# A change to a kernel

A Trainium2 kernel in raw Bass. Each change is traced through the code before it is run; then its result is given, and at the end why.

## The inputs

From the reference program:

~~~python
D_MODEL = 2048
BATCH = 1
SEQ = 256
DEPTH = 1
DEC_BATCH = 8
DEC_SEQ = 8
PAST_LEN = 2048
PAGE_SIZE = 128
HG_HEADS = 8
HG_DK = 128
HG_DV = 128
HG_WIDTH = HG_HEADS * HG_DV
HG_CHUNK = 64
DA_HEADS = 8
DA_DH = 64
DA_DV = 2 * DA_DH
DA_WIDTH = DA_HEADS * DA_DV
N_BUCKETS = 32
REL_MAX_DISTANCE = 128
Q_BLOCK = 128
D_FF = ((8 * D_MODEL // 3 + 255) // 256) * 256
RMS_EPS = 1e-6
NEG_INF = -1e30
_IN_SIZES = (HG_HEADS * HG_DK, HG_HEADS * HG_DK, HG_WIDTH, HG_WIDTH,
             2 * DA_HEADS * DA_DH, 2 * DA_HEADS * DA_DH, DA_WIDTH, D_MODEL, D_MODEL)
IN_SPLIT_POINTS = tuple(int(s) for s in np.cumsum(_IN_SIZES)[:-1])
N_IN = int(sum(_IN_SIZES))
kernel_name = 'hgrn2_diffattn_gated_hybrid_step'
_drawn_inputs = setup_inputs
def setup_inputs(seed: int = 0) -> dict:
    key = jax.random.key(seed)
    ks = jax.random.split(key, 26)
    n_pages = PAST_LEN // PAGE_SIZE
    n_used = DEC_BATCH * n_pages
    n_pool = n_used + max(1, n_used // 4)
    f32 = jnp.float32
    def nrm(k, shape, scale):
        return jax.random.normal(k, shape, f32) * scale
    def gain(k, shape):
        return 1.0 + 0.02 * jax.random.normal(k, shape, f32)
    page_table = jax.random.permutation(ks[5], n_pool)[:n_used].reshape(DEC_BATCH, n_pages).astype(jnp.int32)
    return {
        'x_prompt': nrm(ks[0], (BATCH, SEQ, D_MODEL), 1.0),
        'x_sample': nrm(ks[1], (DEC_BATCH, DEC_SEQ, D_MODEL), 1.0),
        'cache_k': nrm(ks[2], (DEPTH, n_pool, PAGE_SIZE, 2 * DA_HEADS, DA_DH), 1.0),
        'cache_v': nrm(ks[3], (DEPTH, n_pool, PAGE_SIZE, DA_HEADS, DA_DV), 1.0),
        'state_hgrn': nrm(ks[4], (DEPTH, DEC_BATCH, HG_HEADS, HG_DK, HG_DV), 0.5),
        'page_table': page_table,
        'norm_mix_pre': gain(ks[6], (DEPTH, D_MODEL)),
        'norm_mix_post': gain(ks[7], (DEPTH, D_MODEL)),
        'norm_ffn_pre': gain(ks[8], (DEPTH, D_MODEL)),
        'norm_ffn_post': gain(ks[9], (DEPTH, D_MODEL)),
        'w_in': nrm(ks[10], (DEPTH, D_MODEL, N_IN), D_MODEL ** -0.5),
        'hg_lb_logits': nrm(ks[11], (DEPTH + 1, HG_HEADS * HG_DK), 0.1),
        'hg_norm_w': gain(ks[12], (DEPTH, HG_DV)),
        'da_lambda_q1': nrm(ks[13], (DEPTH, DA_DH), 0.1),
        'da_lambda_k1': nrm(ks[14], (DEPTH, DA_DH), 0.1),
        'da_lambda_q2': nrm(ks[15], (DEPTH, DA_DH), 0.1),
        'da_lambda_k2': nrm(ks[16], (DEPTH, DA_DH), 0.1),
        'da_subln_w': gain(ks[17], (DEPTH, DA_DV)),
        'rel_bias_table': nrm(ks[18], (N_BUCKETS, 2 * DA_HEADS), 0.5),
        'w_branch_hg': nrm(ks[19], (DEPTH, HG_WIDTH, D_MODEL), HG_WIDTH ** -0.5),
        'w_branch_da': nrm(ks[20], (DEPTH, DA_WIDTH, D_MODEL), DA_WIDTH ** -0.5),
        'w_out': nrm(ks[21], (DEPTH, D_MODEL, D_MODEL), D_MODEL ** -0.5),
        'w_ffn_up': nrm(ks[22], (DEPTH, D_MODEL, 2 * D_FF), D_MODEL ** -0.5),
        'w_ffn_down': nrm(ks[23], (DEPTH, D_FF, D_MODEL), D_FF ** -0.5),
    }
def setup_inputs(seed=0):
    import zlib
    import numpy as np
    out = dict(_drawn_inputs(seed))
    spreads = {}
    factors = {'norm_mix_post': 3.429,
     'norm_ffn_pre': 3.44,
     'norm_ffn_post': 4.814,
     'hg_norm_w': 6.201,
     'da_subln_w': 4.38}
    for name, (base, spread) in spreads.items():
        noise = np.random.default_rng([zlib.crc32(name.encode()), seed]).standard_normal(out[name].shape)
        drawn = base * np.exp(spread * noise) if base else spread * noise
        out[name] = jnp.asarray(drawn.astype(out[name].dtype))
    for name, factor in factors.items():
        out[name] = (out[name] * factor).astype(out[name].dtype)
    return out
~~~

## The kernel

This version passes the check below. Parts that the changes do not touch are left out, as marked.

~~~python
from contextlib import ExitStack
import concourse.bass as bass
from concourse import mybir
ALU = mybir.AluOpType
ACT = mybir.ActivationFunctionType
AX_X = mybir.AxisListType.X
F32 = mybir.dt.float32
F32R = mybir.dt.float32r
I32 = mybir.dt.int32
P = 128
D_MODEL, D_FF = 2048, 5632
SEQ, NB, NQ = 256, 8, 8
T = SEQ + NB * NQ
HEADS, MAPS, DH, DV = 8, 16, 64, 128
PAGE, PAGES, POOL = 128, 16, 160
PAST = PAGE * PAGES
# ... lines 17 to 24 left out
RAW, HALVES = 8, 4
# ... lines 26 to 41 left out
        self.use, self.ahead = {}, {}
# ... lines 43 to 68 left out
class Steps:
    def __init__(self, sem, names, lead=0):
        self.sem, self.names, self.lead, self.next = sem, names.split(), lead, 0
    def at(self, rnd, name):
        return len(self.names) * (rnd + self.lead) + self.names.index(name) + 1
    def begin(self):
        self.next = 0
    def done(self, ins, name):
        assert self.names[self.next] == name, (self.names[self.next], name)
        self.next += 1
        ins.then_inc(self.sem, 1)
    def last(self, rnd):
        return self.at(rnd, self.names[-1])
def build(nc, xT, ck, cv, st, pt, w_in, w_hg, w_da, w_out, w_up, w_dn, nrm, hgw, lbl, lamv,
          table, c_ident, c_scan, c_causal, c_own, c_pick, c_hot,
          y_T, k_T, v_T, h_p, h_s):
    with ExitStack() as ctx:
        def sb(name, shape, dt=F32, where=None):
            return (where or ctx).enter_context(nc.sbuf_tensor(name, shape, dt))
# ... lines 88 to 91 left out
        v_rows = nc.dram_tensor("v_rows", (NB * NQ, HEADS, DV), F32, kind="Internal").ap()
# ... lines 93 to 102 left out
        pages = sb("pages", [1, NB * PAGES], I32)
# ... lines 104 to 106 left out
        ps = ctx.enter_context(nc.psum_tensor("ps", [P, 8, 512], F32))
# ... lines 108 to 123 left out
        v_all = sb("v_all", [NB * NQ, HEADS * DV], F32, at_x)
# ... lines 125 to 133 left out
        s0 = sb("s0", [P, NB, DV], F32, at_r)
# ... lines 135 to 148 left out
        state = sb("state", [P, 2, DV], F32, at_r)
        s_mid = sb("s_mid", [P, DV], F32, at_r)
# ... lines 151 to 159 left out
        G = sb("G", [P, T], F32, at_h)
        eG = sb("eG", [P, T], F32, at_h)
        kd = fg
        qg_all = sb("qg_all", [P, 2 * CHUNK + T + CHUNK], F32, at_h)
        q_grown, qg, q_tail = qg_all[:, 0:2 * CHUNK], qg_all[:, 2 * CHUNK:2 * CHUNK + T], qg_all[:, 2 * CHUNK + T:]
        v_tok = sb("v_tok", [P, 2, P], F32, at_h)
        i_tok = sb("i_tok", [P, 3, DV], F32, at_h)
        kd_tok = sb("kd_tok", [P, 3, P], F32, at_h)
        i_own = sb("i_own", [P, 2, DV], F32, at_h)
        s_at = sb("s_at", [P, 2, 3 * P], F32, at_h)
        pd2 = sb("pd2", [P, 3 * P], F32, at_h)
        pd = sb("pd", [P, 3 * P], F32, at_h)
        pdt = pd2.rearrange("p (c k) -> p c k", c=3)
        e_neg = pd2[:, 0:T]
        kg = sb("kg", [P, 3 * P], F32, at_h)
        KG_SMP = 2 * P
        at_h.close()
        at_mix = ExitStack()
# ... lines 178 to 183 stand in the diff
        at_mix.close()
        at_r.close()
        at_in.close()
        at_ring.close()
        sb("raw_kept", [P, RAW, 1024])
        at_branch = ExitStack()
        sb("below_branch", [P, 4, T], F32, at_branch)
        gates = sb("gates", [P, 2, 4, T], F32, at_branch)
        sb("ring_end", [P, 256], F32, at_branch)
        sb("x_hi_kept", [P, KT, T], F32, at_branch)
        s_smp = sb("s_smp", [P, HEADS * NB * NQ], F32, at_branch)
        sb("below_m", [P, 1792], F32, at_branch)
        m_hi = sb("m_hi", [P, KT, T], F32R, at_branch)
        m_lo = sb("m_lo", [P, KT, T], F32R, at_branch)
        br_hi = [x_hi[:, 0:HEADS, :], sb("br_hi1", [P, HEADS, T], F32R, at_branch)]
        br_lo = [x_hi[:, HEADS:, :], sb("br_lo1", [P, HEADS, T], F32R, at_branch)]
        G4 = [gates[:, 0], gates[:, 1], stage[0][:, :, :], stage[1][:, :, :]]
# ... lines 201 to 237 left out
        h_pe = Steps(sem("h_pe"), "vk scores i_t kd_t a ds pd_t o_s0 pv o ds_s", 1)
        h_act = Steps(sem("h_act"), "ef tok lg even eG p i_tok kd_tok pdt i_smp o_att", 1)
        h_vec = Steps(sem("h_vec"), "i_smp fg kin s max nmax G Gd even qk qkd rc rcl pd2 pd aT st1 mid st2 own o s_three s_new", 1)
        passed = sem("passed")
        h_pool = Steps(sem("h_pool"), "stored", 1)
        head_stored = sem("head_stored")
        page_used = sem("page_used")
# ... lines 245 to 252 left out
        v_act = Steps(sem("v_act"), "p0 pn o", 1)
# ... lines 254 to 275 left out
        g_vec = Steps(sem("g_vec"), "p0 s0 p1 s1")
        t_act = Steps(sem("t_act"), "q0 w0 q1 w1 q2 w2 q3 w3 q4 w4 q5 w5 q6 w6 q7 w7")
        t_vec = Steps(sem("t_vec"), "s0 s1 s2 s3 s4 s5 s6")
        y_pe = Steps(sem("y_pe"), "ss rs p0 p1 p2 p3 p4")
# ... lines 280 to 290 left out
        def split_hi(act, r, slot, use, first=False):
# ... lines 292 to 295 left out
        def split_lo(dve, r, slot, q=None):
            half = (slot if q is None else q) % HALVES
            dve.wait_ge(hi_ready, r + 1)
            dve.tensor_tensor(w_lo[half][:, :], raw[slot][:, :],
                              w_hi[half][:, :].bitcast(F32), ALU.subtract).then_inc(lo_ready, 1)
        def first_hi(act, r, slot, use):
            act.wait_ge(raw_landed[slot], 16 * use)
            if not isinstance(r, int) or r >= HALVES:
                act.wait_ge(granule_used, r - HALVES + 1)
            act.activation(w_hi[slot % HALVES][:, :], raw[slot][:, :], ACT.Copy).then_inc(hi_ready, 1)
        def ring_of(r):
            return RING_ROUND if not isinstance(r, int) or 0 < r < LAST else RING_FIRST if r == 0 else RING_LAST
# ... lines 308 to 329 left out
        def products(pe, r, slot, xh, xl, bank, q, nq, free, by_bank=True):
# ... lines 331 to 340 left out
            for m in range(4):
# ... lines 342 to 344 left out
                for c in range(2):
                    first, last = q == 0 and c == 0, q == nq - 1 and c == 1
                    pe.matmul(out, wh[:, c, m, :], paired(xh(c)), start=first, stop=False)
                    pe.matmul(out, wl[:, c, m, :], paired(xh(c)), start=False, stop=False)
                    mm = pe.matmul(out, wh[:, c, m, :], paired(xl(c)), start=False, stop=last)
# ... lines 350 to 352 left out
        def half_products(pe, w, x, bank, first, last):
            for m in range(4):
                for c in range(2):
                    mm = pe.matmul(ps[:, bank + m, 0:T], w.rearrange("p (c m k) -> p c m k", c=2, m=4)[:, c, m, :],
                                   paired(x(c)), start=first and c == 0, stop=last and c == 1)
                if last and bank == 0 and m < 3:
# ... lines 359 to 370 left out
        def in_products(pe, r, q, free, bank=0):
# ... lines 372 to 384 left out
        def last_sums(pe, src, last, bank, at):
            for c in range(2):
                token_sums(pe, c, last, bank, at, start=False, stop=True)
            token_sums(pe, 2, src, bank, at, start=True, stop=False)
            return token_sums(pe, 2, last, bank, at, start=False, stop=True)
# ... lines 390 to 407 left out
        def page_biases(pool, j):
            first, last = slice(32 * j, 32 * j + 16), slice(32 * j + 16, 32 * j + 32)
            for m in range(2):
                row, two = (4 * j + m) * P * BIAS_L, [2 * P * BIAS_L, 2]
                for dst, at, step, n in ((near[last, m, :], P - 1, BIAS_L - 1, NEAR), (near[first, m, 0:PAGE], 0, BIAS_L, PAGE),
                                         (near[first, m, PAGE:], 2 * P, BIAS_L, NQ), (far[first, m, :], 0, BIAS_L, 2),
                                         (far[last, m, :], 0, BIAS_L, 2)):
                    pool.dma_start(dst, bass.AP(bias_rows.tensor, row + at, [two, [step, NQ], [1, n]])).then_inc(mix_landed, 16)
        def head_loads(pool, h):
            pool.wait_ge(h_pe.sem, h_pe.at(h - 1, "scores"))
            pool.wait_ge(h_vec.sem, h_vec.at(h - 1, "nmax"))
# ... lines 419 to 424 left out
        def state_load(pool, h):
            pool.wait_ge(h_vec.sem, h_vec.at(h, "nmax"))
            pool.dma_start(s0[:, :, :], st.rearrange("b h p v -> h p b v")[
                bass.ds(h, 1)].rearrange("a p b v -> (a p) b v")).then_inc(s0_landed, 16)
        def read_set(dve, s, to, stored, bank=0):
# ... lines 430 to 437 left out
        def act_head(act, q, h):
            x = stage[0]
            if q == 1:
                h_act.begin()
                act.wait_ge(set_out, 4 * hg_set(h) + 2)
                act.wait_ge(h_pool.sem, h_pool.last(h - 1))
                h_act.done(act.activation(kin[:, :], x[:, 1, :], ACT.Sigmoid), "ef")
                act.wait_ge(h_pe.sem, h_pe.at(h, "vk"))
                h_act.done(act.activation(v_tok[:, :, :], ps[:, 6, 0:2 * P].rearrange("p (c d) -> p c d", c=2),
                                          ACT.Copy), "tok")
            if q == 2:
                act.wait_ge(h_vec.sem, h_vec.at(h, "kin"))
                h_act.done(act.activation(lg[:, :], fg[:, :], ACT.Ln), "lg")
            if q == 3:
                act.wait_ge(h_vec.sem, h_vec.at(h, "Gd"))
# ... lines 453 to 459 left out
                act.wait_ge(h_vec.sem, h_vec.at(h, "nmax"))
# ... lines 461 to 466 left out
            if q == 4:
                act.wait_ge(h_pe.sem, h_pe.at(h, "i_t"))
                h_act.done(by_token(act, i_tok, 6, 2), "i_tok")
            if q == 5:
                act.wait_ge(h_pe.sem, h_pe.at(h, "kd_t"))
                h_act.done(by_token(act, kd_tok, 4, 3), "kd_tok")
                act.wait_ge(h_pe.sem, h_pe.at(h, "pd_t"))
                h_act.done(act.activation(pdt[:, :, :], ps[:, 4, 0:3 * P].rearrange("p (c d) -> p c d", c=3),
                                          ACT.Copy), "pdt")
                act.wait_ge(h_pe.sem, h_pe.at(h, "o_s0"))
                h_act.done(act.activation(i_tok[:, 2, :], ps[:, 6, 2 * P:3 * P], ACT.Copy), "i_smp")
            if q == 7:
                act.wait_ge(h_pe.sem, h_pe.at(h, "pv"))
                h_act.done(act.activation(o_da[:, bass.ds(h, 1), 0:SEQ].rearrange("p a t -> p (a t)"),
                                          ps[:, 6, 0:SEQ], ACT.Copy), "o_att")
        def by_token(act, dst, bank, blocks):
            return act.activation(dst[:, 0:blocks, :], ps[:, bank, 0:blocks * P].rearrange("p (c d) -> p c d", c=blocks),
                                  ACT.Copy)
        kg_smp = kg[:, KG_SMP:].rearrange("p (j s t) -> p j s t", j=4, s=2)
        def by_chunks(tokens):
# ... lines 487 to 492 stand in the diff
                dve.wait_ge(h_vec.sem, h_vec.at(h, name))
            x = stage[0]
            if q == 1:
                h_vec.begin()
                dve.wait_ge(set_out, 4 * hg_set(h) + 3)
                h_vec.done(dve.tensor_copy(i_smp[:, :, 1, :], by_four(x[:, 2, :])), "i_smp")
                dve.wait_ge(h_act.sem, h_act.at(h, "ef"))
                chain(dve.tensor_scalar(fg[:, :], kin[:, :], omlb[:, bass.ds(h, 1)], lb[:, bass.ds(h, 1)],
                                        ALU.mult, ALU.add), "fg")
                h_vec.done(dve.tensor_scalar(kin[:, :], fg[:, :], -1.0, 1.0, ALU.mult, ALU.add), "kin")
                dve.wait_ge(h_pe.sem, h_pe.at(h, "scores"))
                for m in range(2):
                    close = mb[:, m, :]
                    dve.scalar_tensor_tensor(s_at[:, m, 0:P], ps[:, 4 + m, 0:P], SCALE, close[:, P:2 * P],
                                             ALU.mult, ALU.add)
                    ins = dve.scalar_tensor_tensor(s_at[:, m, P:3 * P], ps[:, 4 + m, P:3 * P], SCALE, close,
                                             ALU.mult, ALU.add)
# ... lines 510 to 514 left out
                h_vec.done(dve.tensor_scalar(nmx[:, :], mx[:, :], -1.0, None, ALU.mult), "nmax")
            if q == 2:
                dve.wait_ge(h_act.sem, h_act.at(h, "lg"))
                chain(dve.tensor_tensor_scan(G[:, :], scan_keep[:, :], lg[:, :], 0.0, ALU.mult, ALU.add), "G")
# ... lines 519 to 522 left out
                h_vec.done(ins, "Gd")
            if q == 3:
# ... lines 525 to 527 left out
                h_vec.done(dve.tensor_tensor(k_pair[:, :, 0, :], by_chunks(kd)[:, :, 0, :], keys[:, :, 0, :],
# ... lines 529 to 535 left out
                dve.wait_ge(h_vec.sem, h_vec.at(h, "even"))
                chain(dve.tensor_tensor(kd[:, 0:SEQ], kd[:, 0:SEQ], kin[:, 0:SEQ], ALU.mult), "qk")
                for c in (0, 2):
                    next_end, now = eG[:, CHUNK * (c + 2) - 1:CHUNK * (c + 2)], slice(CHUNK * c, CHUNK * c + CHUNK)
                    dve.tensor_scalar(kd[:, now], kd[:, now], next_end, None, ALU.mult)
                dve.tensor_scalar(q_tail, qg[:, 3 * CHUNK:SEQ], eG[:, 3 * CHUNK - 1:3 * CHUNK], None, ALU.mult)
                q_smp = qg[:, SEQ:T].rearrange("p (j g t) -> p j g t", g=2, t=NQ)
                q_at = q_pad[:, :, :]
                q_two = bass.AP(q_at.tensor, q_at.offset, [list(q_at.ap[0]), [3 * NQ, 4], [2 * NQ, 2], [1, NQ]])
                h_vec.done(dve.tensor_copy(q_two, q_smp), "qkd")
            if q == 4:
                dve.wait_ge(h_act.sem, h_act.at(h, "p"))
                chain(dve.reciprocal(rc[:, :], sm[:, :]), "rc")
                chain(dve.tensor_scalar(rc[:, 2:4], rc[:, 2:4], neg_lam[:, 0:1], None, ALU.mult), "rcl")
                spans = ((0, P), (P, 3 * P))
                for b, (c0, c1) in enumerate(spans):
                    ins = dve.tensor_scalar(pd2[:, c0:c1], s_at[:, 1, c0:c1], rc[:, 2 + b:3 + b], None, ALU.mult)
                chain(ins, "pd2")
                for b, (c0, c1) in enumerate(spans):
                    ins = dve.scalar_tensor_tensor(pd[:, c0:c1], s_at[:, 0, c0:c1], rc[:, b:b + 1],
                                                   pd2[:, c0:c1], ALU.mult, ALU.add)
                h_vec.done(ins, "pd")
            def new_state(j):
# ... lines 559 to 565 stand in the diff
                dve.sem_inc(passed, 1)
                h_vec.done(dve.copy_predicated(aT[:, :], causal[:, :], ps[:, 5, 0:T]), "aT")
                third, fourth = (eG[:, CHUNK * c + CHUNK - 1:CHUNK * c + CHUNK] for c in (2, 3))
                dve.wait_ge(h_pe.sem, h_pe.at(h, "ds"))
                chain(dve.tensor_copy(state[:, 0, :], ps[:, 4, 0:DV]), "st1")
                chain(dve.tensor_scalar(s_mid[:, :], state[:, 0, :], third, None, ALU.mult), "mid")
                h_vec.done(dve.scalar_tensor_tensor(state[:, 1, :], s_mid[:, :], fourth, ps[:, 4, DV:2 * DV],
                                                    ALU.mult, ALU.add), "st2")
            if q == 6:
                dve.wait_ge(h_act.sem, h_act.at(h, "i_smp"))
                h_vec.done(dve.tensor_tensor(
                    i_own[:, :, :], i_tok[:, 2:3, :].broadcast_to([P, 2, DV]),
                    own[:, :].unsqueeze(2).broadcast_to([P, 2, DV]), ALU.mult), "own")
            if q == 7:
                dve.wait_ge(h_pe.sem, h_pe.at(h, "o"))
                h_vec.done(dve.tensor_copy(o_hg[:, bass.ds(h, 1), :].rearrange("p a t -> p (a t)"),
                                           ps[:, 4, 0:T]), "o")
            if q == 10:
                dve.wait_ge(h_pe.sem, h_pe.at(h, "ds_s"))
# ... lines 585 to 590 stand in the diff
            span = [slice(CHUNK * c, CHUNK * (c + 1)) for c in range(CHUNKS)]
            def to_tokens(src, samples, bank):
                pe.sem_inc(passed, 1)
                for j, tokens in enumerate((src[:, 0:P], src[:, P:SEQ], samples.rearrange("p j s t -> p (j s t)"))):
                    ins = pe.transpose(ps[:, bank, j * P:(j + 1) * P], tokens, ident[:, :])
                return ins
            if q == 0:
                h_pe.begin()
                pe.wait_ge(head_landed, HEAD_LOADS * (h + 1))
                pe.wait_ge(v_vec.sem, v_vec.last(h - 1))
                for j in range(2):
                    ins = pe.transpose(ps[:, 6, j * P:(j + 1) * P], mv[:, j * P:(j + 1) * P], ident[:, :])
                h_pe.done(ins, "vk")
                for m in range(2):
                    own_q, own_k = mq[DH * m:DH * m + DH, :], mk[DH * m:DH * m + DH, :]
                    pe.matmul(ps[:, 4 + m, 0:P], own_q[:, 0:P], own_k[:, 0:P], start=True, stop=True)
                    ins = pe.matmul(ps[:, 4 + m, P:3 * P], own_q[:, P:SEQ], own_k[:, 0:SEQ], start=True, stop=True)
                h_pe.done(ins, "scores")
            if q == 1:
                pe.wait_ge(set_out, 4 * hg_set(h) + 3)
                pe.wait_ge(h_vec.sem, h_vec.at(h, "i_smp"))
                pe.wait_ge(h_act.sem, h_act.at(h, "tok"))
                h_pe.done(to_tokens(x[:, 2, :], i_smp[:, :, :, :], 6), "i_t")
            if q == 3:
                pe.wait_ge(k_act.sem, k_act.at(h, "g0"))
                pe.wait_ge(h_vec.sem, h_vec.at(h, "qkd"))
                h_pe.done(to_tokens(kd, kd_smp[:, :, :, :], 4), "kd_t")
                for b in range(2):
                    even = q_grown[:, CHUNK * b:CHUNK * b + CHUNK]
                    pair = bass.AP(even.tensor, even.offset, [list(even.ap[0]), [(3 + b) * CHUNK, 2], [1, CHUNK]])
                    pe.matmul(ps[:, 5, P * b:P * b + P], kg[:, P * b:P * b + P], pair, start=True, stop=True)
                h_pe.done(pe.matmul(ps[:, 5, SEQ:T], kg[:, KG_SMP:KG_SMP + P], qg[:, SEQ:T], start=True, stop=True), "a")
            if q == 5:
                pe.wait_ge(h_vec.sem, h_vec.at(h, "st2"))
                for j in range(3):
                    ins = pe.transpose(ps[:, 4, j * P:(j + 1) * P], pd[:, j * P:(j + 1) * P], ident[:, :])
                h_pe.done(ins, "pd_t")
                pe.wait_ge(s0_landed, 16 * h + 16)
                pe.sem_inc(passed, 1)
                for g in range(2):
                    for j in range(4):
                        ins = pe.matmul(ps[32 * j:32 * j + 16, 6, 2 * P:3 * P], q_pad[:, j, NQ * g:NQ * g + 16],
                                        s0[:, 2 * j + g, :], start=g == 0, stop=g == 1)
                h_pe.done(ins, "o_s0")
            if q == 7:
# ... lines 636 to 645 stand in the diff
                for k in range(2):
                    ins = pe.matmul(ps[:, 4, k * DV:(k + 1) * DV], kd_tok[:, k, :], i_tok[:, k, :], start=True, stop=True)
                h_pe.done(ins, "ds")
            if q == 5:
                pe.wait_ge(h_act.sem, h_act.at(h, "i_smp"))
                pe.matmul(ps[:, 6, 0:P], v_tok[:, 0, :], pdt[:, 0, :], start=True, stop=True)
                pe.matmul(ps[:, 6, P:2 * P], v_tok[:, 0, :], pdt[:, 1, :], start=True, stop=False)
                h_pe.done(pe.matmul(ps[:, 6, P:2 * P], v_tok[:, 1, :], pdt[:, 2, :], start=False, stop=True), "pv")
                pe.wait_ge(h_vec.sem, h_vec.at(h, "st2"))
                pe.matmul(ps[:, 4, 0:P], i_tok[:, 0, :], aT[:, 0:P], start=True, stop=True)
                pe.matmul(ps[:, 4, P:SEQ], i_tok[:, 1, :], aT[:, P:SEQ], start=True, stop=False)
                third = qg[:, 2 * CHUNK:3 * CHUNK]
                later = bass.AP(third.tensor, third.offset, [list(third.ap[0]), [T - 2 * CHUNK, 2], [1, CHUNK]])
                pe.matmul(ps[:, 4, P:SEQ], state[:, 0, :], later, start=False, stop=True)
                h_pe.done(pe.matmul(ps[:, 4, SEQ:T], i_tok[:, 2, :], aT[:, SEQ:T], start=True, stop=True), "o")
        def store_set(pool, s, at, tile):
            pool.wait_ge(set_out, 4 * s + 4)
            pool.dma_start(uT[bass.ds(tile, 4)].rearrange("c p t -> p c t"), stage[at][:, :, :]).then_inc(u_stored, 16)
        HEAD_STORES = 16 * 2
        def pool_head(pool, h):
            one = bass.ds(h, 1)
            pool.wait_ge(h_vec.sem, h_vec.at(h, "s_new"))
            pool.sem_inc(passed, 1)
# ... lines 669 to 671 left out
        def freed(eng, r, ahead):
# ... lines 673 to 680 left out
            else:
                eng.wait_ge(page_used, PAGES * rnd + q + 1)
        def by_head(t, d, two, one):
            return bass.AP(t.tensor, t.offset + d, [list(t.ap[0]), [two, 4], [one, 2], [1, NQ]])
        def sync_round(sp, r):
            ring, page_of = ring_of(r), {}
            for kind, q in ring.slot:
                slot = ring.slot[kind, q]
                if kind in "KV":
                    if kind == "K":
                        page_of[q] = sp.value_load(pages[0:1, bass.ds(r * PAGES + q, 1)], min_val=0, max_val=POOL - 1)
                    page = page_of[q]
                    src = (ck if kind == "K" else cv)[bass.ds(page, 1)].rearrange("a p n -> (a p) n")
                else:
                    src = (branch_w(0, q) if kind == "D" and isinstance(r, int) and r == LAST
# ... lines 696 to 699 left out
        def act_pages(act, r, what):
            if what == "q":
                k_act.begin()
                v_act.begin()
                act.wait_ge(mix_landed, MIX_LOADS)
                act.activation(q_rows[:, :, 3 * NQ:4 * NQ], q_all[:, :, bass.ds(NQ * r, NQ)], ACT.Copy, scale=SCALE)
                k_act.done(act.activation(k_own[:, :, :], k_all[:, :, bass.ds(NQ * r, NQ)], ACT.Copy), "q")
            elif what in ("g0", "g1"):
                g = int(what[1])
                act.wait_ge(k_pe.sem, k_pe.at(r, f"s{g}"))
                w = 4 * PAGE if g == 0 else 3 * PAGE
                for m in range(2):
                    ins = act.activation(s_all[:, m, g * 4 * PAGE:g * 4 * PAGE + w], ps[:, MAP_BANK[m], 0:w],
                                         ACT.Identity, bias=far[:, m, 0:1])
                k_act.done(ins, what)
            elif what == "p":
                act.wait_ge(k_vec.sem, k_vec.at(r, "nmx"))
                for m in range(2):
                    ins = act.activation(s_all[:, m, :], s_all[:, m, :], ACT.Exp, bias=mxk[:, 5, m:m + 1],
                                         accum_out=l_all[:, 0, m:m + 1])
# ... lines 720 to 726 stand in the diff
            elif what == "rt":
                act.wait_ge(k_pool.sem, k_pool.at(r, "ss"))
                k_act.done(act.activation(n_rs, sq_all[:, 0:T], ACT.Sqrt, scale=1.0 / DV, bias=eps_c[:, 0:1]), "rt")
                k_act.done(act.activation(n_rs2, sq_all[:, T:], ACT.Sqrt, scale=1.0 / DV,
                                          bias=eps_c[:, 0:1]), "rt_da")
            elif what == "silu":
                act.wait_ge(set_out, 4 * hg_set(r) + 4)
                k_act.done(act.activation(n_e[:, :], stage[0][:, 3, :], ACT.Sigmoid), "silu")
            elif what == "p0":
                act.wait_ge(v_pe.sem, v_pe.at(r, "pt"))
                v_act.done(act.activation(p_keys[:, 0:4, :], ps[:, 4, :].rearrange("p (c k) -> p c k", c=4), ACT.Copy), "p0")
            elif what == "pn":
                act.wait_ge(v_pe.sem, v_pe.at(r, "pt"))
                v_act.done(act.activation(p_new[0:NQ, :], ps[0:NQ, 7, 0:P], ACT.Copy), "pn")
            else:
                act.wait_ge(v_pe.sem, v_pe.at(r, "new"))
                v_act.done(act.activation(o_rows[:, :], ps[:, 6, 0:2 * DV], ACT.Copy), "o")
        def vec_pages(dve, r, what):
# ... lines 745 to 749 left out
            if what == "new":
# ... lines 751 to 753 left out
                k_vec.done(dve.tensor_tensor(s_all[:, :, HALF:], ps[:, 4:6, 3 * P:3 * P + NQ], near[:, :, PAGE:], ALU.add), "new")
# ... lines 755 to 760 left out
            elif what == "most":
                dve.wait_ge(k_act.sem, k_act.at(r, "g1"))
                chain(dve.tensor_tensor(s_all[:, :, HALF - PAGE:HALF], ps[:, 5:8:2, 3 * PAGE:], near[:, :, 0:PAGE],
                                        ALU.add), "near")
                chain(dve.tensor_reduce(mxk[:, 1, :], s_all[:, :, 4 * PAGE:], AX_X, ALU.max), "m1")
                chain(dve.tensor_tensor(mxk[:, 2, :], mxk[:, 0, :], mxk[:, 1, :], ALU.max), "mx")
                dve.sem_inc(passed, 1)
# ... lines 768 to 770 left out
            elif what == "differ":
                dve.wait_ge(k_act.sem, k_act.at(r, "p"))
                dve.sem_inc(passed, 1)
                chain(dve.stream_shuffle(l_all[:, 1, :], l_all[:, 0, :], OTHER_HALF), "l")
                chain(dve.tensor_tensor(l_all[:, 2, :], l_all[:, 0, :], l_all[:, 1, :], ALU.add), "sum")
# ... lines 776 to 778 left out
                k_vec.done(dve.scalar_tensor_tensor(s_all[:, 0, :], s_all[:, 0, :], l_all[:, 3, 0:1], s_all[:, 1, :],
                                                    ALU.mult, ALU.add), "pd")
# ... lines 781 to 792 left out
            else:
                dve.wait_ge(v_pe.sem, v_pe.at(r, "ot"))
                v_vec.done(dve.tensor_copy(
                    o_da[:, :, bass.ds(SEQ + NQ * r, NQ)].rearrange("p (j e) q -> p j e q", e=2),
                    by_head(ps[:, 6, 2 * DV:4 * DV], 0, 32, DV + NQ)), "o")
        def new_scores(pe, r):
# ... lines 799 to 801 left out
            pe.sem_inc(passed, 1)
            for e in range(2):
                for j in range(4):
                    for m in range(2):
                        h, own, rows = 2 * j + e, slice(DH * m, DH * m + DH), own_rows(1, e)
# ... lines 807 to 809 left out
        def own_rows(half, e):
            at = 3 * NQ - 2 * NQ * half - NQ * e
            return slice(at, at + 32)
        def scores(pe, r, g):
            for kind, p in BURSTS[g]:
                pe.wait_ge(*landed(r, (kind, p)))
            if g:
                pe.wait_ge(k_act.sem, k_act.at(r, "g0"))
                pe.sem_inc(passed, 1)
            else:
                pe.wait_ge(h_vec.sem, h_vec.at(r, "s"))
                pe.sem_inc(passed, 1)
            for half in range(2):
                at = ring_of(r).slot["K", 8 * half + QUAD * g]
                for e in range(2):
                    for j in range(4):
                        for m in range(2):
                            h, own = 2 * j + e, slice(DH * m, DH * m + DH)
                            ins = pe.matmul(ps[32 * j:32 * j + 32, MAP_BANK[m], :], q_rows[own, h, own_rows(half, e)],
                                            raw_all[own, at:at + QUAD, h * PAGE:(h + 1) * PAGE],
                                            start=half == 0 and e == 0, stop=half == 1 and e == 1)
# ... lines 831 to 850 stand in the diff
                for j in range(4):
                    at = 32 * j + 16 * half
                    ins = pe.matmul(ps[32 * j:32 * j + 16, 6, 0:2 * DV], p_keys[:, p % 8, at:at + 16],
                                    raw[slot][:, 2 * DV * j:2 * DV * (j + 1)], start=p == 0, stop=False)
                ins.then_inc(page_used, 1)
        def new_values(pe, r):
            for j in range(4):
                ins = pe.matmul(ps[32 * j:32 * j + 16, 6, 0:2 * DV], p_new[:, 32 * j + 16:32 * j + 32],
                                v_new[:, 2 * DV * j:2 * DV * (j + 1)], start=False, stop=True)
            v_pe.done(ins, "new")
        def turn_back(pe, r):
            pe.wait_ge(v_act.sem, v_act.at(r, "o"))
            for e in range(2):
                ins = pe.transpose(ps[:, 6, 2 * DV + e * P:2 * DV + (e + 1) * P], o_rows[:, e * DV:(e + 1) * DV],
                                   ident[:, :])
            v_pe.done(ins, "ot")
        def act_gates(act, r):
            act_pages(act, r, "q")
            for q in range(1, 8):
                round_hi(act, r, "A", q)
                act_head(act, q, r)
                if q == 1:
                    act_pages(act, r, "silu")
                if q in (3, 7):
                    act_pages(act, r, f"g{q // 4}")
                if q == 5 and isinstance(r, int):
                    act.wait_ge(granule_used, 8 * FIRST + 16 * r + 3)
                    d_act.done(act.activation(in_halves(br_hi[0][:, 0:6, :]), by_parity(o_hg[:, 0:6, :]), ACT.Copy), "h6")
        def act_round(act, r):
            act_gates(act, r)
            for q in range(8):
                round_hi(act, r, "D", q)
# ... lines 883 to 886 left out
                if q == 4:
                    act_pages(act, r, "p0")
                    act_pages(act, r, "pn")
# ... lines 890 to 893 left out
        def act_last(act):
# ... lines 895 to 902 left out
            act_pages(act, r, "p0")
            act_pages(act, r, "pn")
# ... lines 905 to 908 left out
            for k in (4, 5):
                branch_hi(act, 0, k)
        def vec_gates(dve, r):
            for q in range(1, 8):
                round_lo(dve, r, "A", q)
                if q == 1:
                    vec_pages(dve, r, "new")
                vec_head(dve, q, r)
                if q == 2:
                    vec_pages(dve, r, "silu")
                if q == 4:
                    vec_pages(dve, r, "m0")
                if q == 7:
                    vec_pages(dve, r, "most")
        def vec_round(dve, r):
            vec_gates(dve, r)
            for q in range(8):
# ... lines 926 to 938 stand in the diff
            read_set(dve, hg_set(r + 1), 0, SETS_U + 1)
            vec_pages(dve, r, "o")
        def vec_last(dve):
            r = LAST
            def low(a, b, name):
                d_vec.done(dve.tensor_tensor(in_halves(br_lo[0][:, a:b, :]), by_parity(o_hg[:, a:b, :]),
                                             in_halves(br_hi[0][:, a:b, :].bitcast(F32)), ALU.subtract), name)
            vec_gates(dve, r)
            dve.wait_ge(d_act.sem, d_act.at(0, "h6"))
            dve.wait_ge(granule_used, 8 * FIRST + 16 * r + 7)
            low(0, 6, "l6")
            round_lo(dve, r, "D", 0)
            read_set(dve, gate_set(r), 1, SETS_U + 2 + r)
            round_lo(dve, r, "D", 1)
            vec_head(dve, 10, r)
            vec_pages(dve, r, "differ")
            round_lo(dve, r, "D", 2)
# ... lines 956 to 994 left out
            pe_branch(pe, 0, 0)
            pe_branch(pe, 0, 1)
            turn(pe, r)
            pe_branch(pe, 0, 2)
            values(pe, r, 0)
            pe_branch(pe, 0, 3)
            values(pe, r, 1)
            new_values(pe, r)
            turn_back(pe, r)
        def square_sums(pool, r):
            pool.wait_ge(k_act.sem, k_act.at(r, "sq"))
            pool.sem_inc(passed, 1)
            k_pool.done(pool.partition_all_reduce(sq_all[:, :], n_sq[:, :], channels=P, reduce_op=bass.bass_isa.ReduceOp.add), "ss")
        def pool_round(pool, r):
            state_load(pool, r)
            if not isinstance(r, int):
# ... lines 1011 to 1018 stand in the diff
            pool.memset(v_new[:, :], 0.0).then_inc(v_n_zero, 1)
            pool.wait_ge(v_n_zero, r + 1)
# ... lines 1021 to 1028 stand in the diff
        BLOCKS = D_MODEL // 512
        half = [slice(0, 4), slice(4, 8)]
        def branch_w(i, k):
            return w_granule(w_hg if k < 8 else w_da, k % 4, 2 * i + k // 4 % 2)
        def branch_hi(act, i, k):
            r = R_BRANCH + 16 * i + k
            split_hi(act, r, r % RAW, r_use(r))
        def branch_lo(dve, i, k):
            r = R_BRANCH + 16 * i + k
            split_lo(dve, r, r % RAW)
        def act_gate_in(act, i, b):
            if b == 0:
                b_act.begin()
            act.wait_ge(gate_landed[b], 16 * i + 16)
            b_act.done(act.activation(G4[b], G4[b], ACT.Sigmoid), f"e{b}")
        def act_merged(act, i, e):
            j = 4 * (2 * i + e)
            act.wait_ge(b_vec.sem, b_vec.at(i, f"sum{e}"))
            b_act.done(act.activation(in_halves(m_hi[:, j:j + 4, :]), by_parity(G4[e]), ACT.Copy), f"hi{e}")
        def act_pair(act, i):
            for k in range(8 if i == 0 else 0, 16):
# ... lines 1050 to 1054 left out
                if i == 0 and k == 8:
                    act_gate_in(act, 0, 0)
                    for b in range(2):
                        act.wait_ge(d_vec.sem, d_vec.at(0, "n"))
                        d_act.done(act.activation(in_halves(br_hi[1][:, half[b], :]), by_parity(o_da[:, half[b], :]), ACT.Copy,
# ... lines 1060 to 1066 left out
        def act_samples(act):
# ... lines 1068 to 1072 left out
            d_act.done(act.activation(s_smp.rearrange("p (b t) -> p b t", b=4), ps[:, 0:4, T:T + P], ACT.Sqrt,
                                      scale=1.0 / DV, bias=eps_c[:, 0:1]), "rt")
# ... lines 1075 to 1079 left out
        def vec_merge(dve, i, e):
            vec_gated(dve, i, "yd", e, 12 + 4 * e)
            dve.wait_ge(b_vec.sem, b_vec.at(i, f"yd{e}"))
            b_vec.done(dve.tensor_tensor(G4[e], G4[e], G4[2 + e], ALU.add), f"sum{e}")
# ... lines 1084 to 1108 left out
        def vec_da_low(dve, b):
            dve.wait_ge(d_act.sem, d_act.at(0, f"dh{b}"))
            lo, hi, o = in_halves(br_lo[1][:, half[b], :]), in_halves(br_hi[1][:, half[b], :].bitcast(F32)), by_parity(o_da[:, half[b], :])
# ... lines 1112 to 1148 left out
        def pool_gates(pool, i):
            if i == 0:
                pool.wait_ge(v_vec.sem, v_vec.last(LAST))
# ... lines 1152 to 1167 left out
        def vec_last_out(dve):
            for m in range(3):
                dve.wait_ge(l_act.sem, l_act.at(0, f"q{m}"))
                l_vec.done(dve.tensor_tensor(sq_sum[:, :], sq_sum[:, :], stage[1][:, m, :], ALU.add), f"s{m}")
                dve.wait_ge(l_vec.sem, l_vec.at(0, f"s{m}"))
        def act_set_out(act, s):
            m_act.begin()
            for m in range(4):
                bank_ready(act, SETS_IN + s, m, R_OUT + 8 * s + 8)
                act.sem_inc(passed, 1)
# ... lines 1178 to 1181 left out
            act.sem_inc(passed, 1)
# ... lines 1183 to 1187 left out
        def vec_squares(dve, buf, st, rnd, part, total):
            st.done(dve.tensor_reduce(sq_part[:, :], buf[:, :, :].rearrange("p m t -> p t m"), AX_X, ALU.add), part)
            dve.wait_ge(st.sem, st.at(rnd, part))
            st.done(dve.tensor_tensor(sq_sum[:, :], sq_sum[:, :], sq_part[:, :], ALU.add), total)
# ... lines 1192 to 1207 left out
        def pe_last_set(pe):
# ... lines 1209 to 1212 left out
            for m in range(4):
                for q in qs:
                    wh = w_hi[q % HALVES][:, :].rearrange("p (c m k) -> p c m k", c=2, m=4)
                    wl = w_lo[q % HALVES][:, :].rearrange("p (c m k) -> p c m k", c=2, m=4)
                    for c in range(2):
                        k, last = 2 * q + c, q == 7 and c == 1
                        pe.matmul(ps[:, m, 0:T], wh[:, c, m, :], paired(m_hi[:, k, :]), start=False, stop=False)
                        pe.matmul(ps[:, m, 0:T], wl[:, c, m, :], paired(m_hi[:, k, :]), start=False, stop=False)
                        mm = pe.matmul(ps[:, m, 0:T], wh[:, c, m, :], paired(m_lo[:, k, :]), start=False, stop=last)
# ... lines 1222 to 1240 left out
        def act_hidden(act, j, at=0):
# ... lines 1242 to 1256 left out
        def vec_hidden(dve, j, at=0):
# ... lines 1258 to 1275 left out
        def vec_ffn_squares(dve, part):
            def add(a, b, name):
                e_vec.done(dve.tensor_tensor(squares[:, a[0]:a[1], :], squares[:, a[0]:a[1], :],
                                             squares[:, b[0]:b[1], :], ALU.add), name)
                dve.wait_ge(e_vec.sem, e_vec.at(0, name))
            dve.wait_ge(e_act.sem, e_act.at(0, f"sq{part + 1}"))
            add((0, 4), (4 * part + 4, 4 * part + 8), f"t{part}")
            if part == 2:
                add((0, 2), (2, 4), "t3")
                add((0, 1), (1, 2), "sum")
        def up_half(pe, w, x, q, part, first, last):
            w4 = w.rearrange("p (c m k) -> p c m k", c=2, m=4)
            for m in range(4):
                for c in range(2):
                    mm = pe.matmul(ps[:, 4 * part + m, 0:T], w4[:, c, m, :], paired(x[:, 2 * q + c, :]),
                                   start=first and c == 0, stop=last and c == 1)
# ... lines 1292 to 1308 left out
        def pe_first_hidden(pe):
# ... lines 1310 to 1320 left out
            for i, (q, part) in enumerate(FIRST_UP):
# ... lines 1322 to 1332 left out
                if i == GATE_END:
                    pe.wait_ge(e_vec.sem, e_vec.at(0, "sum"))
                    for e in range(2):
                        own = slice(T // 2 * e, T // 2 * e + T // 2)
# ... lines 1337 to 1392 left out
        def vec_end_sq(dve):
            for m in range(7):
                dve.wait_ge(t_act.sem, t_act.at(0, f"q{m}"))
                t_vec.done(dve.tensor_tensor(sq_sum[:, :], sq_sum[:, :], stage[m // 4][:, m % 4, :], ALU.add), f"s{m}")
# ... lines 1397 to 1423 left out
        def act_rest(act):
# ... lines 1425 to 1460 left out
            def granule(pas, k, r, slot, use, q):
# ... lines 1462 to 1472 left out
                if pas and q in (4, 5) and isinstance(k, int):
# ... lines 1474 to 1485 left out
        def vec_rest(dve):
# ... lines 1487 to 1489 left out
            dve.sem_inc(m_vec.sem, len(m_vec.names))
# ... lines 1491 to 1508 left out
            def plus_x(a, e):
                return dve.tensor_tensor(o_all[:, a:e, :], o_all[:, a:e, :], mixed[:, a:e, :], ALU.add)
# ... lines 1511 to 1547 left out
            def granule(pas, k, r, slot, use, q):
# ... lines 1549 to 1558 left out
                if pas and (q == 3 or q == 4 and isinstance(k, int)):
# ... lines 1560 to 1566 left out
            for b, (a, e) in enumerate(Y_PARTS):
# ... lines 1568 to 1573 left out
                else:
                    chain(scaled, f"m{b}", y_vec)
                    y_vec.done(dve.tensor_tensor(ffn[:, a:e, :], o_all[:, a:e, :], ffn[:, a:e, :], ALU.add), f"y{b}")
        def pe_rest(pe):
# ... lines 1578 to 1594 left out
            def down_granule(pas, k, r, slot, use, q):
# ... lines 1596 to 1598 left out
                for m in range(8):
# ... lines 1600 to 1603 left out
                    c = slice(P * m, P * m + P)
                    add = dict(start=False, stop=q > 3, skip_group_check=q > 3)
                    pe.matmul(ps[:, m, 0:T], wh[:, c], xh, **dict(add, start=q == 0))
                    pe.matmul(ps[:, m, 0:T], wl[:, c], xh, **add)
                    ins = pe.matmul(ps[:, m, 0:T], wh[:, c], xl, **dict(add, stop=q >= 3))
# ... lines 1609 to 1611 left out
            def down_end(pas, k, r, slot, use, q):
# ... lines 1613 to 1615 left out
                for m in range(8):
                    c = slice(P * m, P * m + P)
                    for back in range(MERGED - 1, -1, -1):
                        at = (slot - back) % HALVES
                        xh, xl = paired(hid_hi[at][:, :]), paired(hid_lo[at][:, :])
                        add = dict(start=False, stop=True, skip_group_check=True)
                        pe.matmul(ps[:, m, 0:T], w_hi[at][:, c], xh, **add)
                        pe.matmul(ps[:, m, 0:T], w_lo[at][:, c], xh, **add)
                        ins = pe.matmul(ps[:, m, 0:T], w_hi[at][:, c], xl, **add)
# ... lines 1625 to 1675 left out
        def _(act):
            for steps in (h_act, k_act, v_act):
                act.sem_inc(steps.sem, len(steps.names))
# ... lines 1679 to 1718 left out
        def _(dve):
# ... lines 1720 to 1722 left out
            for steps in (h_vec, k_vec, v_vec):
                dve.sem_inc(steps.sem, len(steps.names))
# ... lines 1725 to 1728 left out
            def lower_bounds():
# ... lines 1730 to 1735 left out
                u_vec.done(dve.tensor_reduce(lam_s[:, 0:2], lam_p[:, :, :], AX_X, ALU.add), "lam_d")
            def lower_bounds_end():
                dve.wait_ge(u_act.sem, u_act.at(0, "lam_e"))
                chain(dve.tensor_tensor(lb_t[:, 5, :], lb_t[:, 3, :], lb_t[:, 4, :], ALU.add), "lb_s")
                chain(dve.reciprocal(lb_t[:, 5, :], lb_t[:, 5, :]), "lb_r")
                chain(dve.tensor_tensor(lb, lb_t[:, 3, :], lb_t[:, 5, :], ALU.mult), "lb")
                u_vec.done(dve.tensor_scalar(omlb, lb, -1.0, 1.0, ALU.mult, ALU.add), "omlb")
                chain(dve.tensor_tensor(lam_s[:, 4:5], lam_s[:, 2:3], lam_s[:, 3:4], ALU.subtract), "lam1")
                chain(dve.tensor_scalar(lam_s[:, 5:6], lam_s[:, 4:5], LAM_INIT, None, ALU.add), "lam2")
                u_vec.done(dve.tensor_scalar(neg_lam[:, :], lam_s[:, 5:6], -1.0, None, ALU.mult), "neg")
            for q in range(8):
# ... lines 1747 to 1752 left out
                if q:
                    dve.wait_ge(u_act.sem, u_act.at(0, f"s{q}"))
                    chain(dve.tensor_tensor(x_sq[0][:, :, :], x_sq[0][:, :, :], x_sq[1 + q % 2][:, :, :], ALU.add), f"a{q}")
                if q == 5:
                    lower_bounds()
            u_vec.done(dve.tensor_tensor(x_sum[:, :], x_sq[0][:, 0, :], x_sq[0][:, 1, :], ALU.add), "sum")
# ... lines 1759 to 1785 left out
        def _(pe):
            for steps in (h_pe, k_pe, v_pe):
                pe.sem_inc(steps.sem, len(steps.names))
# ... lines 1789 to 1825 left out
        def _(pool):
            pool.sem_inc(h_pool.sem, 1)
            pool.sem_inc(k_pool.sem, 1)
            pool.sem_inc(stage_free, 2)
# ... lines 1830 to 1834 left out
            for n in range(SETS_U):
# ... lines 1836 to 1840 left out
                pool.sem_inc(stage_free, 1)
# ... lines 1842 to 1864 left out
def kernel(**inputs):
# ... lines 1866 to 1876 left out
    both = [t.reshape(2, HEADS, DH).transpose(1, 0, 2).reshape(-1) for t in (dq, dk)]
# ... lines 1878 to 1900 left out
    arrays = {
        "xT": np.concatenate([a["x_prompt"][0], a["x_sample"].reshape(NB * NQ, D_MODEL)]).T.reshape(KT, P, T),
        "ck": a["cache_k"][0].reshape(POOL, PAGE, 2, HEADS, DH).transpose(0, 2, 4, 3, 1).reshape(POOL, P, HEADS * PAGE),
        "cv": a["cache_v"][0].reshape(POOL, PAGE, HEADS * DV),
# ... lines 1905 to 1918 left out
    outs = {"y_T": (KT, P, T), "k_T": (HEADS, P, T), "v_T": (HEADS, DV, T), "h_p": (HEADS, P, DV),
            "h_s": (NB, HEADS, P, DV)}
# ... lines 1921 to 1928 left out
    v = r["v_T"].reshape(HEADS, DV, T).transpose(2, 0, 1)
    return (y[:SEQ].reshape(1, SEQ, D_MODEL), y[SEQ:].reshape(NB, NQ, D_MODEL),
            k[:SEQ].reshape(1, 1, SEQ, MAPS, DH), v[:SEQ].reshape(1, 1, SEQ, HEADS, DV),
            r["h_p"].reshape(1, 1, HEADS, P, DV), k[SEQ:].reshape(1, NB, NQ, MAPS, DH),
            v[SEQ:].reshape(1, NB, NQ, HEADS, DV), r["h_s"].reshape(1, NB, HEADS, P, DV))
~~~

## The check

Each version is built for the chip and then run in the instruction-level simulator with its race detector on. The run must end, and the outputs must be finite and agree with the reference within bounds. A version can fail by a data race, a semaphore race, a deadlock, NaN or inf, wrong values, a read of memory that it has not written, or a refusal by the build. The simulator fills memory that was never written with NaN and refuses most reads of bytes that still belong to an earlier tile. The race detector takes semaphore waits and drains, with what follows from them, as order. Queue order serves between TensorE's matmuls and transposes, except in the row-tile case below; on another engine it does not order a compute instruction's write after an earlier compute instruction's read, whatever the distance. It also counts as data races, when nothing orders them, two engines on one PSUM bank and 32-partition quadrant, reads included; two matmuls from different row tiles of one tiling mode into one bank and quadrant; and two Pool instructions in which different Q7 cores both read or both write the same 16 partitions, the cores being counted from each operand's start partition. A wait on an engine's compute instruction covers its earlier compute instructions. Most reads of SBUF or PSUM bytes last written under another tensor's name are refused, padding included.

## Change 1, to the kernel above

~~~diff
--- before.py
+++ after.py
@@ -178,6 +178,7 @@
         p_keys = sb("p_keys", [P, PAGES // 2, P], F32, at_mix)
         v_new = sb("v_new", [P, HEADS * DV], F32, at_mix)
         o_rows = sb("o_rows", [P, 2 * DV], F32, at_mix)
+        sb("below_sq", [P, 3 * P + 3 * P], F32, at_mix)
         n_sq = sb("n_sq", [P, T + SEQ], F32, at_mix)
         n_rs, n_rs2 = n_sq[:, 0:T], n_sq[:, T:]
         sq_all = sb("sq_all", [P, T + SEQ], F32, at_mix)
@@ -487,6 +488,7 @@
             return tokens[:, 0:SEQ].rearrange("p (b s t) -> p b s t", b=2, s=2)
         def by_four(tokens):
             return tokens[:, SEQ:T].rearrange("p (j t) -> p j t", j=4)
+        STATE_AT = (0, 0, 2 * DV, 0)
         def vec_head(dve, q, h):
             def chain(ins, name):
                 h_vec.done(ins, name)
@@ -559,7 +561,8 @@
                 for k in (2 * j, 2 * j + 1):
                     last = SEQ + NQ * k + NQ - 1
                     ins = dve.scalar_tensor_tensor(s0[:, k, :], s0[:, k, :], eG[:, last:last + 1],
-                                                   ps[:, 4 + j, k % 2 * DV:(k % 2 + 1) * DV], ALU.mult, ALU.add)
+                                                   ps[:, 4 + j, STATE_AT[j] + k % 2 * DV:STATE_AT[j] + (k % 2 + 1) * DV],
+                                                   ALU.mult, ALU.add)
                 return ins
             if q == 5:
                 dve.wait_ge(h_pe.sem, h_pe.at(h, "a"))
@@ -585,6 +588,9 @@
                 for j in (0, 1):
                     new_state(j)
                 h_vec.done(new_state(3), "s_three")
+                if not isinstance(h, int):
+                    dve.wait_ge(page_used, PAGES * h + PAGES // 2)
+                    dve.sem_inc(passed, 1)
                 h_vec.done(new_state(2), "s_new")
         def pe_head(pe, q, h):
             x = stage[0]
@@ -636,10 +642,14 @@
                 pe.wait_ge(h_act.sem, h_act.at(h, "o_att"))
                 pe.wait_ge(h_vec.sem, h_vec.at(h, "o"))
                 pe.wait_ge(k_vec.sem, k_vec.at(h, "near"))
-                for j in range(4):
-                    t = slice(32 * j, 32 * j + 32)
-                    ins = pe.matmul(ps[:, 4 + j, 0:2 * DV], kd_tok[t, 2, :], i_own[t, :, :], start=True, stop=True)
-                h_pe.done(ins, "ds_s")
+                if isinstance(h, int):
+                    state_sums(pe, h)
+        def state_sums(pe, h):
+            for j in range(4):
+                t = slice(32 * j, 32 * j + 32)
+                ins = pe.matmul(ps[:, 4 + j, STATE_AT[j]:STATE_AT[j] + 2 * DV], kd_tok[t, 2, :], i_own[t, :, :],
+                                start=True, stop=True)
+            h_pe.done(ins, "ds_s")
         def pe_behind(pe, q, h):
             if q == 3:
                 pe.wait_ge(h_act.sem, h_act.at(h, "kd_tok"))
@@ -720,7 +730,7 @@
                 k_act.done(ins, "p")
             elif what == "sq":
                 act.wait_ge(h_vec.sem, h_vec.at(r, "o"))
-                act.wait_ge(h_pe.sem, h_pe.last(r))
+                act.wait_ge(h_pe.sem, h_pe.at(r, "o"))
                 act.activation(n_rs, o_hg[:, bass.ds(r, 1), :].rearrange("p a t -> p (a t)"), ACT.Square)
                 k_act.done(act.activation(n_rs2, o_da[:, bass.ds(r, 1), 0:SEQ].rearrange("p a t -> p (a t)"),
                                           ACT.Square), "sq")
@@ -831,20 +841,23 @@
                 k_pe.done(ins, f"{'hs'[half]}{g}")
         def turn(pe, r):
             pe.wait_ge(k_vec.sem, k_vec.at(r, "pd"))
-            pe.wait_ge(h_vec.sem, h_vec.at(r, "s_three"))
+            if isinstance(r, int):
+                pe.wait_ge(h_vec.sem, h_vec.at(r, "s_new"))
             pe.sem_inc(passed, 1)
             for t in range(PAGES // 2):
                 pe.transpose(ps[:, 4 + t // 4, t % 4 * P:(t % 4 + 1) * P], s_all[:, 0, t * PAGE:(t + 1) * PAGE], ident[:, :])
             v_pe.done(pe.transpose(ps[0:NQ, 7, 0:P], s_all[:, 0, HALF:], ident[:, :]), "pt")
         def values(pe, r, half):
             if half == 0:
-                pe.wait_ge(h_vec.sem, h_vec.last(r))
-                pe.wait_ge(v_act.sem, v_act.at(r, "p0"))
+                pe.wait_ge(v_act.sem, v_act.at(r, "pn"))
                 pe.wait_ge(v_vec.sem, v_vec.at(r, "p1"))
             else:
-                pe.wait_ge(v_act.sem, v_act.at(r, "pn"))
+                pe.wait_ge(h_vec.sem, h_vec.at(r, "s_new"))
+                pe.sem_inc(passed, 1)
                 pe.wait_ge(v_n_landed, 16 * r + 16)
             pe.sem_inc(passed, 1)
+            if half == 0 and not isinstance(r, int):
+                state_sums(pe, r)
             for p in range(PAGES // 2 * half, PAGES // 2 * (half + 1)):
                 pe.wait_ge(*landed(r, ("V", p)))
                 slot = ring_of(r).slot["V", p]
@@ -926,13 +939,13 @@
                 round_lo(dve, r, "D", q)
                 if q == 0:
                     read_set(dve, gate_set(r), 1, SETS_U + 2 + r)
-                    vec_head(dve, 10, r)
                 if q == 1:
                     vec_pages(dve, r, "differ")
                 if q == 4:
                     vec_pages(dve, r, "p1")
                 if q == 6:
                     vec_pages(dve, r, "norm")
+                    vec_head(dve, 10, r)
                 if q == 7:
                     vec_pages(dve, r, "norm_da")
             round_lo(dve, r + 1, "A", 0)
@@ -1011,8 +1024,7 @@
                 head_loads(pool, r + 1)
             store_set(pool, gate_set(r), 1, GATE + 4 * r)
             k_pool.begin()
-            if isinstance(r, int):
-                square_sums(pool, r)
+            square_sums(pool, r)
             pool_head(pool, r)
             pool.wait_ge(u_stored, 16 * (SETS_U + 1) + 16 * r)
             pool.sem_inc(stage_free, 1)
@@ -1021,8 +1033,6 @@
             pool.sem_inc(passed, 1)
             pool.dma_start(v_new[0:NQ, :], v_rows.rearrange("(b q) h d -> b q (h d)", q=NQ)[
                 bass.ds(r, 1)].rearrange("a q d -> (a q) d")).then_inc(v_n_landed, 16)
-            if not isinstance(r, int):
-                square_sums(pool, r)
             pool.wait_ge(head_stored, HEAD_STORES * (r + 1))
             pool.sem_inc(h_pool.sem, 1)
         MIX_LOADS = 16 * (2 + 40)
~~~

### Trace

1. Hunks in order.
- `below_sq`: 768 floats inserted before `n_sq`, so `n_sq` and `sq_all` move up.
- `STATE_AT = (0, 0, 2 * DV, 0)`: column of each state product.
- `new_state`: bank 6 is read at columns 256:512.
- `vec_head` q 10: in a loop round, `page_used` is awaited before `new_state(2)`.
- `pe_head` q 7: `state_sums` stays there only for an int round.
- ACT `sq`: waits `h_pe` "o" instead of `h_pe.last`.
- `turn` and `values`: waits rearranged, and `state_sums` goes into `values(r, 0)`.
- `vec_round`: `vec_head(dve, 10, r)` goes from q 0 to after "norm" at q 6.
- `pool_round`: `square_sums` always precedes `pool_head`.

2. Int rounds. `act_gates` does "h6" for an int round, and that is a single-shot step of the last round. So in the functions that the diff changes int means LAST, and the others carry a register.

3. Step order of `h_pe`. Its names end "pv o ds_s", and `done` asserts the order. `pe_behind` q 5 issues "o". In a loop round "ds_s" now comes in `values(r, 0)`. Could `h_pe.begin()` for r+1 come first? `pe_head` q 0 waits `v_vec.last(h - 1)`, whose "o" needs "ot" from `turn_back`, which follows `values`. Issuing it sooner would already have hung. The order holds. `h_vec` still ends "o s_three s_new".

4. PSUM before the state products. `pe_head` q 7 keeps its waits on "o_att", "o" and "near", so banks 4 to 7 are drained of those readers. `turn` then writes bank 4 (t 0 to 3), bank 5 (t 4 to 7) and bank 7. ACT reads bank 4 (p0), then bank 7 (pn); DVE reads bank 5 (p1). `values(r, 0)` waits "pn", which covers "p0", and "p1". Only then does `state_sums` write bank 4 0:256, bank 5 0:256, bank 6 256:512 and bank 7 0:256. No reader is left behind.

5. Bank 6 is shared. Values write columns 0:256 with `start=p == 0`. By the Trainium skill's PSUM page, a first matmul clears written bits over the bank and quadrant, not data. The j=2 product is already complete as a single-matmul group, so its bytes in 256:512 survive. Row tiles: j=2 uses rows 64 to 95 with 128 columns; the values matmuls use all 128 rows with 16 columns. These are not two row tiles of one tiling mode, and the bytes are disjoint. The four state products go to four different banks.

6. DVE reads. After "ds_s", `new_state(0)`, `(1)` and `(3)` read banks 4, 5 and 7 while PE, of banks 4 to 7, writes only bank 6. For bank 6, DVE waits `page_used >= 16h + 8`. Each `p` increments once, on its last j, so round 0 reaches 8 after half 0, round 3 reaches 56. Half 1 starts with `pe.wait_ge(h_vec.sem, h_vec.at(r, "s_new"))`, so PE cannot write bank 6 during the read, nor push the count past that value early. All printed increments of this semaphore are PE's, in order. No bank conflict and no semaphore race appears.

7. The LAST round. `state_sums` runs at q 7, `turn` now waits "s_new", which is later than both old waits. `vec_last` issues `vec_head(dve, 10, r)` before "differ", and "differ" produces the "pd" that `turn` also needs. No cycle. `values(r, 0)` needs no separate `h_vec` wait, since `turn` took it. "s_new" without a `page_used` wait is right there, as no values have yet been issued.

8. Does the delayed DVE step hang the loop? Chain: `norm` needs "rt", which needs `k_pool` "ss", which needs "sq", which needs `h_pe` "o". With the old wait on `h_pe.last`, "sq" would have waited on the later product; it no longer does. Pool now runs `square_sums` before `pool_head`, whose "s_new" is behind `norm` on DVE; the old order would have been a cycle, and the diff breaks it. `values(r, 0)` needs p1 (DVE q 4) and pn (ACT q 4), both ahead of DVE q 6. `values(r, 1)` needs "s_new" from DVE q 6; split 6 needs granule D2 consumed, four halves back. `v_n_landed` follows `pool_head`, thus "s_new", and is awaited only in half 1. The exact places of `turn` and `values` among the D granules of `pe_round`, and the ring order, are left out. They would have to put half 0 behind D7 to close a cycle.

9. Overlays. `at_mix` takes over `at_h` space. In floats: `p_keys` 0 to 1024, `v_new` to 2048, `o_rows` to 2304, pad to 3072, `n_sq` to 3648, `sq_all` to 4224. In `at_h`, with X floats in the unprinted lines 151 to 159: `eG` X+320 to X+640, `i_tok` X+1408 to X+1792, `kd_tok` to X+2176, `i_own` to X+2432, `s_at` to X+3200, `pd2` to X+3584. Does `n_sq` at 3072 meet `kd_tok` or `i_own`, which the late "ds_s" now reads after "sq"? Clear exactly when X is at most 640. X is not printed. At X = 640, two [P, T] tiles, `n_sq` begins where `i_own` ends and `sq_all` ends where `pd2` ends, so the pad fits that layout exactly. A third such tile would make a race.

10. Remaining overlays at X = 640. `s_at` and `pd2` are finished when "sq" writes, because "o" comes after "pv" and the `pd` chain. `new_state` reads `eG` only at columns 263 to 319, floats 1223 to 1279, inside `v_new` and outside `p_keys`. `v_new` is cleared after `pool_head` has waited "s_new". `o_rows` is written after "new", thus after "ds_s". In the next round `s_at` is rewritten after "scores", which follows `v_vec.last` of this round, itself after norm_da on DVE; both `s_at` column spans and both `pd2` spans are fully written before reading.

11. Pool and s0. `pool_head` stores after "s_new", and `head_stored` is still awaited before the round's credit. `partition_all_reduce` reads `n_sq` after "sq" as before. The total of `at_mix` grows to 4224 floats, below `at_h`'s X+4352, so no space is added.

12. Weighing. Every moved wait has a replacement. The riskiest new access is `new_state(2)` reading bank 6 amid the values, closed by the `page_used` wait on one side and the "s_new" wait of half 1 on the other. Two unseen points remain: X and the placement in `pe_round`. The exact fit of the pad favours the first, the p0/p1 and norm positions the second. The forecast is a pass, with a data race on `kd_tok` or `i_own` as the leading alternative.

Verdict before the run: it passes the check (chance of passing: 75 in 100).

### Result

The version passed the check.

## Why change 1 passed

A near version failed with a data race:

~~~text
PsumBankConflict: PSUM bank conflict (core 0): DVE READ(ps) and the earlier PE WRITE(ps) both use PSUM bank 6, partitions 0-31, and nothing orders them: the earlier instruction is PE instruction #1800 and engine DVE is only synchronized with PE instructions through #1783.
Prior Instruction I-6887 :  PE Matmult wait:S[raw_landed8]>=R[PE_tmp_6884] out=[dt.float32@ps_set+3072:[[4096, 16], [1, 256]]] in=[dt.float32@raw_set+8192:[[12288, 128], [1, 256]], dt.float32@p_keys_set+512:[[1024, 128], [1, 16]]] start_tensor_calc=False stop_tensor_calc=False tile_size=(128, 32) tile_position=(0, 0) 
[cut]
~~~

From that version to this one:

~~~diff
--- before.py
+++ after.py
@@ -589,4 +589,7 @@
                     new_state(j)
                 h_vec.done(new_state(3), "s_three")
+                if not isinstance(h, int):
+                    dve.wait_ge(page_used, PAGES * h + PAGES // 2)
+                    dve.sem_inc(passed, 1)
                 h_vec.done(new_state(2), "s_new")
         def pe_head(pe, q, h):
@@ -850,4 +853,6 @@
                 pe.wait_ge(v_vec.sem, v_vec.at(r, "p1"))
             else:
+                pe.wait_ge(h_vec.sem, h_vec.at(r, "s_new"))
+                pe.sem_inc(passed, 1)
                 pe.wait_ge(v_n_landed, 16 * r + 16)
             pe.sem_inc(passed, 1)
@@ -869,6 +874,4 @@
         def turn_back(pe, r):
             pe.wait_ge(v_act.sem, v_act.at(r, "o"))
-            if not isinstance(r, int):
-                pe.wait_ge(h_vec.sem, h_vec.at(r, "s_new"))
             for e in range(2):
                 ins = pe.transpose(ps[:, 6, 2 * DV + e * P:2 * DV + (e + 1) * P], o_rows[:, e * DV:(e + 1) * DV],
@@ -942,6 +945,6 @@
                     vec_pages(dve, r, "p1")
                 if q == 6:
+                    vec_pages(dve, r, "norm")
                     vec_head(dve, 10, r)
-                    vec_pages(dve, r, "norm")
                 if q == 7:
                     vec_pages(dve, r, "norm_da")
~~~

The version holds because DVE's late read of bank 6 is fenced on both sides. In a loop round `state_sums` now runs in `values(r, 0)`, and the j=2 product goes to bank 6, columns 256:512, while the values matmuls write columns 0:256 of that bank. Disjoint columns do not help: by the check's rule, and the Trainium skill's PSUM page, two engines on one bank and quadrant collide, reads included.

`new_state(2)` reads bank 6 only after `dve.wait_ge(page_used, PAGES * h + PAGES // 2)`, so all eight pages of half 0 are done. Half 1 starts behind `pe.wait_ge(h_vec.sem, h_vec.at(r, "s_new"))`, so PE is out of the bank until that read is over.

The near version lacked both waits; its only printed `s_new` wait on PE in a loop round was in `turn_back`, after all values. Its message names a DVE read of `ps` against a PE write to bank 6, partitions 0-31. The PE instruction has 16 output partitions, 256 columns and `p_keys` as operand, hence a values matmul; `p_keys_set+512` is page 4 with `at` 0, so j=0 of half 0. The message therefore shows the missing `page_used` side, and the half 1 side is read from the code. Of the printed DVE reads of bank 6, the other one, `v_vec` "o", waits for "ot", which follows all values; that leaves `new_state(2)`. Moving "norm" ahead of q 10 also keeps the new wait from delaying "norm"; that this was needed is not run.

On a chip. No chip run of this version is shown, and a pass in the simulator leaves that open.

The trace in hindsight. The forecast was right. Step 6 decided it: it closes the bank 6 read with the `page_used` wait before and the "s_new" wait after, which the near version's message confirms as the live risk. Step 8's chains through `norm`, "sq" and `pool_head` agree with the printed lines, except that the wait of `norm` on "rt" is not printed, and the placement of `turn` and `values` in `pe_round` was left out; the pass settles that no deadlock arises in this run. Step 9 rested on the unprinted X; the pass settles that no race was reported on `kd_tok` or `i_own`, though X itself stays unknown. Its float totals recount correctly: 3072, 3648 and 4224. Step 10 took X = 640 as a guess. Two sentences are false, without bearing on the forecast. Step 7 calls "s_new" later than both old waits: it is later than "s_three", but the old `h_vec.last(r)` of `values` is "s_new" itself, and "pd" comes after it in `vec_last`. Step 8 ends by naming half 0 behind D7 as the only placement that closes a cycle; by its own clause on D2, half 1 ahead of D2 would close one too.

To carry over. When one engine's PSUM read is moved among another engine's matmuls into the same bank, check that waits fence the read on both sides; disjoint columns of one bank and quadrant do not keep the two engines apart.
